# A change to a kernel

A Trainium2 kernel in raw Bass. Each change is traced through the code before it is run; then its result is given, and at the end why.

## The inputs

From the reference program:

~~~python
D_MODEL = 1024
BATCH = 1
SEQ = 512
DEPTH = 1
HEAD_DIM = 64
FOX_HEADS = 6
FOX_WIDTH = FOX_HEADS * HEAD_DIM
POOL_GROUPS = 4
POOL_GROUP_DIM = 64
POOL_WINDOWS = (2, 4, 8, 16)
POOL_WIDTH = POOL_GROUPS * POOL_GROUP_DIM
NSA_HEADS = 6
NSA_KV_HEADS = 2
NSA_REP = NSA_HEADS // NSA_KV_HEADS
NSA_WIDTH = NSA_HEADS * HEAD_DIM
KV_WIDTH = NSA_KV_HEADS * HEAD_DIM
N_BRANCH = 3
CMP_LEN = 32
CMP_STRIDE = 16
CMP_HIDDEN = 256
SEL_BLOCK = 64
SEL_TOPN = 16
WINDOW = 512
FORCE_SCORE = 1.0e4
Q_BLOCK = 128
MIX_WIDTH = FOX_WIDTH + POOL_WIDTH + NSA_WIDTH
IN_SPLITS = (FOX_WIDTH, FOX_WIDTH, FOX_WIDTH, FOX_HEADS, POOL_WIDTH, NSA_WIDTH,
             KV_WIDTH, KV_WIDTH, KV_WIDTH, KV_WIDTH, KV_WIDTH, KV_WIDTH, NSA_HEADS * N_BRANCH)
IN_WIDTH = 3 * FOX_WIDTH + FOX_HEADS + POOL_WIDTH + NSA_WIDTH + 6 * KV_WIDTH + NSA_HEADS * N_BRANCH
MEM_LEN = 256
MEM_HEADS = 4
MEM_HEAD_DIM = D_MODEL // MEM_HEADS
N_GROUPS = 4
EXPERTS_PER_GROUP = 4
FINE_TOP_K = 2
EXPERT_FF = 512
~~~

The reference program's inputs, by name, type and shape:

~~~text
x: float32 [1, 512, 1024]
mem: float32 [1, 256, 1024]
mix_norm_g: float32 [1, 1024]
w_in: float32 [1, 1024, 2584]
fox_forget_b: float32 [1, 6]
pool_w: float32 [1, 4, 64, 64]
pool_scale: float32 [1, 256]
cmp_pe_k: float32 [1, 32, 64]
cmp_pe_v: float32 [1, 32, 64]
cmp_w1_k: float32 [1, 2048, 256]
cmp_w2_k: float32 [1, 256, 64]
cmp_w1_v: float32 [1, 2048, 256]
cmp_w2_v: float32 [1, 256, 64]
nsa_gate_b: float32 [1, 18]
w_out: float32 [1, 1024, 1024]
xattn_norm_g: float32 [1, 1024]
mem_norm_g: float32 [1, 1024]
xattn_wq: float32 [1, 1024, 1024]
xattn_wk: float32 [1, 1024, 1024]
xattn_wv: float32 [1, 1024, 1024]
xattn_wo: float32 [1, 1024, 1024]
ffn_norm_g: float32 [1, 1024]
router_coarse_w: float32 [1, 1024, 4]
router_coarse_b: float32 [1, 4]
router_fine_w: float32 [1, 1024, 16]
router_fine_b: float32 [1, 16]
exp_w_gate: float32 [1, 16, 1024, 512]
exp_w_up: float32 [1, 16, 1024, 512]
exp_w_down: float32 [1, 16, 512, 1024]
final_norm_g: float32 [1024]
~~~

## The kernel

This version passes the check below. Parts that the changes do not touch are left out, as marked.

~~~python
import concourse.bass as bass
from concourse import mybir
from contextlib import ExitStack
F32 = mybir.dt.float32
F32R = mybir.dt.float32r
BF16 = mybir.dt.bfloat16
I32 = mybir.dt.int32
ALU = mybir.AluOpType
ACT = mybir.ActivationFunctionType
AX = mybir.AxisListType
P = 128
D = 1024
KD = D // P
T = 512
NT = T // P
DH = 64
FOX_H = 6
NSA_H = 6
NSA_G = 2
NSA_R = NSA_H // NSA_G
FOX_W = FOX_H * DH
POOL_W = 256
# ... lines 23 to 25 left out
SMALL_W = FOX_H + 3 * NSA_H
CMP_LEN, CMP_STRIDE = 32, 16
N_CMP = T // CMP_STRIDE - 1
CMP_PAD = 32
CMP_HID = 256
MEM = 256
MT = MEM // P
MEM_H = 4
NEXP = 16
NGRP = 4
# ... lines 36 to 39 left out
ROUT_W = NGRP + NEXP
PIECE = 2048
RAW = 3
CPART = 1024
SPLIT = 2
MRAW, MSPLIT = 6, 3
# ... lines 46 to 52 stand in the diff
    names = ["fq", "fk", "fv", "ff", "pool", "nq", "kcm", "vcm", "ksl", "vsl", "kwn", "vwn", "gate"]
    widths = [FOX_W, FOX_W, FOX_W, FOX_H, POOL_W, NSA_W] + [KV_W] * 6 + [3 * NSA_H]
# ... lines 55 to 59 left out
def build(nc, A, C, out):
    O = offsets()
    with ExitStack() as ctx:
        def sb(name, shape, dt=F32):
            return ctx.enter_context(nc.sbuf_tensor(name, shape, dt))
        def sem(name):
            return ctx.enter_context(nc.semaphore(name))
        def dram(name, shape, dt=F32):
# ... lines 68 to 71 left out
        with nc.sbuf_tensor("ahi", [P, KD, T], F32R) as ahi, nc.sbuf_tensor("alo", [P, KD, T], F32R) as alo:
# ... lines 73 to 79 left out
        with nc.sbuf_tensor("cw_hi", [P, CPART], F32R) as cw_hi, nc.sbuf_tensor("cw_lo", [P, CPART], F32R) as cw_lo:
            pass
        gbc = sb("gbc", [P, D])
        tok = sb("tok", [P, 4, D])
# ... lines 84 to 93 stand in the diff
        gT = sb("gT", [P, 2, 2, 2 * N_CMP])
        pcon = sb("pcon", [P, 2, 17])
        pscale_t = sb("pscale_t", [P, 2])
        bias24 = sb("bias24", [P, SMALL_W])
        rbias = sb("rbias", [P, ROUT_W])
        half = sb("half", [P, 1])
        stat = sb("stat", [P, 3, 20])
# ... lines 101 to 115 left out
        ps = [ctx.enter_context(nc.psum_tensor(f"ps{i}", [P, 512], F32)) for i in range(8)]
# ... lines 117 to 143 left out
        X, at = carve(0, NT, D)
# ... lines 145 to 150 left out
        H3, at = carve(NT * D + KD * (T + MEM), NT, D)
# ... lines 152 to 155 left out
        KG = [tok[:, 2 + b, :].rearrange("p (g t) -> p g t", g=NSA_G) for b in range(2)]
        Pr = [work[:, 512 * b:512 * b + 512] for b in range(3)] + [tok[:, 0, 0:512]]
        PTr = [work[:, 1536 + 512 * b:2048 + 512 * b] for b in range(2)] + [tok[:, 0, 512:1024]]
        tri = work[:, 0:T]
        vwT = tok[:, 3, 0:T]
        cw_raw = tok[:, 1, :]
# ... lines 162 to 169 stand in the diff
        Ub, Sa, Sb = (work[:, UW * b:UW * (b + 1)] for b in range(3))
        pooled = work[:, 3 * UW:3 * UW + 2 * T].rearrange("p (f t) -> p f t", f=2)
        identb, maskb, maskc, sut, ones = (bfc[:, P * b:P * (b + 1)] for b in range(5))
        invw, corr, pscale = pcon[:, :, 0:1], pcon[:, :, 1:17], pscale_t[:, :].unsqueeze(2)
# ... lines 174 to 190 left out
        win, wout = A["w_in"][0], A["w_out"][0]
# ... lines 192 to 194 left out
        KEY = {}
# ... lines 196 to 200 left out
        def two(key, w, c0, eng="act"):
# ... lines 202 to 219 left out
        def quarter(key, w, b, tiles, eng):
            src = w[512 * (b % 2):512 * (b % 2 + 1), 512 * (b // 2):512 * (b // 2 + 1)]
# ... lines 222 to 233 left out
        ND = len(pieces)
        NMP = ND + 4
        ORDER = sorted(KEY, key=KEY.get)
        of_piece = [[g for g, x in enumerate(groups) if x[0] == n] for n in range(ND)]
# ... lines 238 to 260 left out
        def moe_full(m):
            i = m % RING
            if i < RAW:
                return raw_full[(ND + i) % RAW], raw_need[ND - RAW + i] + 16 * (m // RING + 1)
            return rawx_full[i - RAW], 16 * (m // RING + 1)
        def moe_split(m):
            i = m % MSPLIT
# ... lines 268 to 274 stand in the diff
        UN = []
        for i in range(NT):
            UN += [(i, "c", g, 0) for g in range(NSA_G)] + [(i, "f", h, i + 1) for h in range(FOX_H)]
            UN += [(i, b, h, i + 1) for h in range(NSA_H) for b in "sw"]
        UX = [(i, "x", h, MT) for i in range(NT) for h in range(MEM_H)]
# ... lines 280 to 313 left out
        PA = Phase("A", UN, 0)
        PX = Phase("X", UX, 72)
# ... lines 316 to 320 left out
        evac = {"act": sem("evac_act"), "dve": sem("evac_dve")}
        ident_in = sem("ident_in")
        const_in = sem("const_in")
        const2_in = sem("const2_in")
        small_in = sem("small_in")
# ... lines 326 to 333 left out
        h_done = sem("h_done")
        ntp_done = sem("ntp_done")
        ntp_hi = sem("ntp_hi")
        ntp_lo = sem("ntp_lo")
        half_set = sem("half_set")
        bf_done = sem("bf_done")
        sm_hi = sem("sm_hi")
        sm_lo = sem("sm_lo")
        smallT_mm = sem("smallT_mm")
        zT_done = sem("zT_done")
        rows_zero = sem("rows_zero")
        small_mm = sem("small_mm")
# ... lines 346 to 381 left out
        x_in = [sem(f"x_in{t}") for t in range(NT)]
        dch = sem("dve_chain")
# ... lines 384 to 389 stand in the diff
        onehot_done = sem("onehot_done")
# ... lines 391 to 415 left out
        NX, NM, N2, N3, N4 = 0, NT, NT + MT, 2 * NT + MT, 3 * NT + MT
        block = ctx.enter_context(nc.Block())
        def wait_consumed(eng, n):
            eng.wait_ge(grp_done, of_piece[n][-1] + 1)
        @block.sync
        def _(sp):
            def load_piece(n):
                if n >= RAW:
                    sp.wait_ge(lo_done, n - RAW + 1)
                for c0, src in pieces[n]:
                    w = src.shape[2]
                    dst = raw[:, n % RAW, :].rearrange("p (k n) -> p k n", k=src.shape[1])[:, :, c0:c0 + w]
                    sp.dma_start(dst, src).then_inc(raw_full[n % RAW], 16)
            x_t = A["x"][0].rearrange("(t p) d -> t p d", p=P)
            m_t = A["mem"][0].rearrange("(t p) d -> t p d", p=P)
            sp.dma_start(X[:, 0, :], x_t[0]).then_inc(x_first[0], 16)
            sp.dma_start(gbc[:, :], A["mix_norm_g"].to_broadcast([P, D])).then_inc(gain_full, 16)
            load_piece(0)
            for t in range(1, NT):
                sp.dma_start(X[:, t, :], x_t[t]).then_inc(x_first[t], 16)
            load_piece(1)
# ... lines 437 to 445 stand in the diff
                else:
                    sp.wait_ge(ntp_done, 2 * NT)
# ... lines 448 to 453 stand in the diff
                    sp.wait_ge(cum_done, 2)
# ... lines 455 to 460 left out
            sp.wait_ge(PA.scores_done, PA.sidx[last_fox] + 1)
            for t in range(NT):
                sp.dma_start(X[:, t, :], x_t[t]).then_inc(x_in[t], 16)
            load_piece(KEY["out2"])
            sp.wait_ge(PA.pv_done, len(UN))
# ... lines 466 to 470 left out
            def load_expert(w, e, half_, m):
                src = w[bass.ds(e, 1), :, :].rearrange("e (p k) f -> p (e k f)", p=P)
                src = src[:, PIECE * half_:PIECE * (half_ + 1)]
                sp.dma_start(moe_raw(m), src).then_inc(moe_full(m)[0], 16)
            for m, (w, e) in enumerate(((wg, 0), (wg, 0), (wu, 0), (wu, 0), (wg, 1), (wg, 1))):
                if m < RAW:
                    sp.wait_ge(lo_done, ND + m - RAW + 1)
                else:
                    sp.wait_ge(grp_done, of_piece[KEY["xo0"]][0] + 1)
                load_expert(w, e, m % 2, m)
            for t in range(NT):
                sp.wait_ge(evac["dve"], evacs(of_piece[ND - 1][t], "dve"))
                sp.dma_start(xod[t * P:(t + 1) * P, :], X[:, t, :]).then_inc(xo_out, 16)
                sp.wait_ge(h_done, N3 + t + 1)
# ... lines 485 to 493 stand in the diff
                sp.wait_ge(h3_out[t], 16)
# ... lines 495 to 499 left out
            def load_turn(j, m0, loads):
                for i, (w, e) in enumerate(loads):
                    sp.wait_ge(lo_done, 6 * (j - 2) + (ND + i + 1))
# ... lines 503 to 525 left out
        def _(pool):
# ... lines 527 to 530 left out
            def rms(q):
# ... lines 532 to 535 left out
                pool.tensor_tensor(stat[:, 2, q:q + 1], stat[:, 1, q:q + 1], half[:, :], ALU.pow).then_inc(rms_done, 1)
            for q in range(NT):
                rms(q)
            pool.dma_start(tri, C["tri"]).then_inc(const_in, 16)
            pool.dma_start(bias24[:, 0:FOX_H], A["fox_forget_b"].to_broadcast([P, FOX_H])).then_inc(const_in, 16)
# ... lines 541 to 546 stand in the diff
            for kv, c in enumerate("kv"):
                pool.dma_start(w2[:, kv, :, :], A[f"cmp_w2_{c}"][0].rearrange("(k p) n -> p k n", p=P))\
                    .then_inc(const2_in, 16)
            pool.wait_ge(pad_done, 1)
            for g in range(4):
                lo = DH * (g % 2)
                pool.dma_start(wpool[lo:lo + DH, g // 2, lo:lo + DH], A["pool_w"][0, g]).then_inc(const2_in, 16)
            pool.dma_start(tabs[:, :], C["tabs"]).then_inc(const2_in, 16)
            pool.dma_start(rbias[:, 0:NGRP], A["router_coarse_b"].to_broadcast([P, NGRP])).then_inc(const2_in, 16)
            pool.dma_start(rbias[:, NGRP:], A["router_fine_b"].to_broadcast([P, NEXP])).then_inc(const2_in, 16)
            pool.wait_ge(h_done, NT)
# ... lines 558 to 582 left out
            def add():
# ... lines 584 to 622 left out
        def _(act):
            a = nc.scalar
            chain = [0]
            def link(ins):
                chain[0] += 1
                ins.then_inc(ach, 1)
                act.wait_ge(ach, chain[0])
            act.dma_start(ident[:, :], C["ident"]).then_inc(ident_in, 16)
            g_x, g_m, g_f, g_o = (A[n] for n in ("xattn_norm_g", "mem_norm_g", "ffn_norm_g", "final_norm_g"))
            def split(n):
# ... lines 633 to 635 left out
                a.activation(whi[:, n % SPLIT, :], raw[:, n % RAW, :], ACT.Copy).then_inc(hi_done, 1)
            def split_expert(m, h=None):
                full, need = moe_full(m)
                act.wait_ge(full, need if h is None else 16 * h + need)
# ... lines 640 to 652 stand in the diff
                for b in range(2):
                    act.wait_ge(ntp_done, 2 * q + b + 1)
                    src = ps[4 + 2 * (q % 2) + b][:, :].rearrange("p (k t) -> p k t", k=4)
                    a.activation(dst[:, 4 * b:4 * b + 4, t * P:(t + 1) * P], src, ACT.Copy).then_inc(ntp_hi, 1)
            def part_hi(i):
                if i == 0:
                    act.wait_ge(h_done, NX + NT)
                act.wait_ge(cw_in, 16 * (i + 1))
                act.wait_ge(cw_used, i)
                a.activation(cw_hi[:, :], cw_raw, ACT.Copy).then_inc(cw_hi_done, 1)
# ... lines 663 to 670 left out
            def evacuate(n):
                key = ORDER[n]
                for g in of_piece[n]:
                    _, kind, idx, c0, w, eng = groups[g]
                    if eng != "act":
                        continue
                    act.wait_ge(grp_done, g + 1)
                    b = ps[bank_of[g]]
                    if key == "fq0":
                        ins = heads_out(Qf, 2 * idx, b, DH ** -0.5)
                    elif key == "fk0":
                        ins = heads_out(Kf, 2 * idx, b, 1.0)
                    elif key in ("fq1", "fk1"):
                        kv = key == "fk1"
                        if idx == 0:
                            ins = heads_out(Kf if kv else Qf, 4, b, 1.0 if kv else DH ** -0.5)
                        else:
                            ins = compress_in(int(kv), b)
                    elif key == "nq0":
                        ins = heads_out(Qn, 2 * idx, b, DH ** -0.5)
                    elif key == "nq1":
                        ins = heads_out(Qn, 4, b, DH ** -0.5) if idx == 0 else heads_out(Ks, 0, b, 1.0)
                    elif key == "fv0":
                        ins = a.activation(Vf[:, idx, 0:256], b[:, 0:256], ACT.Copy)
                    elif key == "fv1":
                        a.activation(Vf[:, idx, 256:384], b[:, 0:P], ACT.Copy)
                        ins = a.activation(Vs[:, idx, :], b[:, P:2 * P], ACT.Copy)
                    elif key == "win":
                        ins = heads_out(Kw, 0, b, 1.0) if idx else a.activation(vwT, b[:, :], ACT.Copy)
                    elif key[:2] == "mk":
                        ins = a.activation(KTm[:, 2 * int(key[2]) + idx, :], b[:, 0:MEM], ACT.Copy)
                    elif key[:2] == "mv":
                        c = 512 * (int(key[2]) // 2)
                        ins = a.activation(Vm[:, idx, c:c + 512], b[:, :], ACT.Copy)
                    else:
                        assert key[:2] == "xq"
                        ins = a.activation(QTx[:, 2 * int(key[2]) + idx, :], b[:, :], ACT.Copy,
                                           scale=(D // MEM_H) ** -0.5)
                    ins.then_inc(evac["act"], 1)
                    i = part_after.get((key, idx), NPART) + 1
                    if i < NPART:
                        part_hi(i)
            def split_after(n):
                if n + SPLIT < ND:
                    split(n + SPLIT)
                else:
                    split_expert(n + SPLIT - ND)
# ... lines 718 to 729 left out
            norm_hi(NX + 1, ahi, 1)
            square_x(3)
            norm_hi(NX + 2, ahi, 2)
# ... lines 733 to 741 stand in the diff
            part_hi(0)
# ... lines 743 to 748 stand in the diff
            act.wait_ge(zexp_done, 1)
            a.activation(zz[:, 3, :, 0:FOX_H], zz[:, 2, :, 0:FOX_H], ACT.Ln, bias=1.0).then_inc(zexp_done, 1)
            dense(4)
            act.wait_ge(cum_mm, 1)
            a.activation(cumr[:, 0, :], ps[5][0:FOX_H, :], ACT.Copy).then_inc(cum_done, 1)
            a.activation(cumr[:, 1, :], ps[5][0:FOX_H, :], ACT.Copy, scale=-1.0).then_inc(cum_done, 1)
            for n in range(4, KEY["out0"]):
# ... lines 756 to 758 left out
                if key in ("fk0", "nq1"):
# ... lines 760 to 762 left out
                    a.activation(gsum[:, kv, :], ps[6 + kv][64:64 + NB, 0:CMP_HID], ACT.Copy).then_inc(gpart_done, 1)
# ... lines 764 to 786 left out
            def attention(ph):
                for k in range(ph.steps):
# ... lines 789 to 798 left out
                    if ph.has(u):
                        i, kind, h, nb = ph.units[u]
                        act.wait_ge(ph.tp_done, u + 1)
                        if u >= len(PTr):
                            act.wait_ge(ph.pv_done, u - len(PTr) + 1)
                        rows_, w = (NSA_R * CMP_PAD, P) if kind == "c" else (P, P * nb)
                        a.activation(PTr[u % len(PTr)][0:rows_, 0:w], ps[3 + u % 2][0:rows_, 0:w], ACT.Copy)\
                            .then_inc(ph.pt_done, 1)
                    for r, i, fb in ph.rounds(k):
                        act.wait_ge(ph.ot_done, r + 1)
# ... lines 809 to 817 stand in the diff
            for t in range(MT):
                q = NM + t
                act.wait_ge(mem_in[t], 16)
                act.wait_ge(PA.ot_done, 2 * NT)
# ... lines 822 to 825 left out
            act.wait_ge(h_done, NM + MT)
            act.dma_start(gbc[:, :], g_x.to_broadcast([P, D])).then_inc(gain_full, 16)
            dense(KEY["out2"])
            dense(KEY["out3"])
            for t in range(NT):
                act.wait_ge(evac["dve"], evacs(of_piece[KEY["out3"]][t], "dve"))
# ... lines 832 to 836 left out
            act.wait_ge(h_done, N3)
            act.dma_start(gbc[:, :], g_f.to_broadcast([P, D])).then_inc(gain_full, 16)
            for n in range(KEY["mv0"], KEY["xo0"]):
                dense(n)
            attention(PX)
            for n in range(KEY["xo0"], ND):
                dense(n)
# ... lines 844 to 857 stand in the diff
            a.activation(R[:, 96:112], R[:, 80:96], ACT.Exp).then_inc(r_exp, 1)
            act.wait_ge(r_step, 2)
            a.activation(R[:, 392:396], R[:, 388:392], ACT.Exp).then_inc(r_exp, 1)
            def xg_hi_out(n):
                for b in range(2):
                    act.wait_ge(xg_tp, n + b + 1)
                    a.activation(xghi[:, 4 * b:4 * b + 4, :], ps[2 + b][:, 0:4 * CHUNK].rearrange("p (k t) -> p k t", k=4),
                                 ACT.Copy).then_inc(xg_hi, 1)
# ... lines 866 to 869 left out
            def he_hi_out(n):
                act.wait_ge(he_tp, n)
                a.activation(hehi, ps[6][:, 0:KF * CHUNK].rearrange("p (k t) -> p k t", k=KF), ACT.Copy).then_inc(he_hi, 1)
# ... lines 873 to 876 left out
            split_expert(2)
            xg_hi_out(0)
            split_expert(3)
# ... lines 880 to 888 stand in the diff
                at, j = MRAW * r, 2 * h + (1 + r)
                base = RING * h + (at + 4)
                split_expert(at + 7, h)
                split_expert(at + 8, h)
# ... lines 893 to 919 left out
        def _(dve):
# ... lines 921 to 926 left out
            def link(ins):
                dve.wait_ge(dch, mark(ins))
            link(v.memset(wpool[:, :, :], 0.0))
            for kv in range(2):
# ... lines 931 to 936 stand in the diff
                                ALU.subtract).then_inc(lo_done, 1)
            def split_expert(m, h=None):
                n = ND + m + 1
                dve.wait_ge(hi_done, n if h is None else RING * h + n)
                hi, lo = moe_split(m)
                v.tensor_tensor(lo, moe_raw(m), hi.bitcast(F32), ALU.subtract).then_inc(lo_done, 1)
# ... lines 943 to 950 stand in the diff
                if N3 <= q < N4:
                    dst, src, gain = dst.rearrange("t (k q) -> t q k", k=KD), by_lane(src), by_lane(gain)
                v.scalar_tensor_tensor(dst, src, stat[:, 2, q:q + 1], gain, ALU.mult, ALU.mult).then_inc(h_done, 1)
            def norm_lo(q, dst, hi, t):
                for b in range(2):
                    dve.wait_ge(ntp_hi, 2 * q + b + 1)
                    src = ps[4 + 2 * (q % 2) + b][:, :].rearrange("p (k t) -> p k t", k=4)
                    sl = (slice(None), slice(4 * b, 4 * b + 4), slice(t * P, (t + 1) * P))
                    v.tensor_tensor(dst[sl], src, hi[sl].bitcast(F32), ALU.subtract).then_inc(ntp_lo, 1)
            def part_lo(i):
                dve.wait_ge(cw_hi_done, i + 1)
                v.tensor_tensor(cw_lo[:, :], cw_raw, cw_hi[:, :].bitcast(F32), ALU.subtract).then_inc(cw_lo_done, 1)
            def pool_tile(f, bank):
                v.tensor_copy(Ub[:, 16:UW], bank[:, :]).then_inc(evac["dve"], 1)
                dve.wait_ge(evac["dve"], f + 1)
                lo_w = POOL_WINDOWS[2 * f]
                src, dst = Ub, Sa
                width = 1
                spans = {}
                while width < POOL_WINDOWS[2 * f + 1]:
# ... lines 971 to 975 left out
                    src, dst = dst, (Sb if dst is Sa else Sa)
# ... lines 977 to 987 left out
            def compress_blocks(kv):
# ... lines 989 to 993 left out
                for g in range(NSA_G):
                    src = KG[kv][:, g, :]
# ... lines 996 to 1006 left out
            def evacuate(n, only=range(NT)):
                key = ORDER[n]
                for g in of_piece[n]:
                    _, kind, idx, c0, w, eng = groups[g]
                    if idx not in only:
                        continue
                    if eng != "dve":
                        continue
                    dve.wait_ge(grp_done, g + 1)
                    b = ps[bank_of[g]]
                    if key == "pool":
                        pool_tile(idx, b)
                    else:
                        c = 512 * (int(key[-1]) // 2)
                        if key == "out1":
                            dve.wait_ge(x_in[idx], 16)
                        v.tensor_tensor(X[:, idx, c:c + 512], b[:, :], X[:, idx, c:c + 512], ALU.add)\
                            .then_inc(evac["dve"], 1)
            def split_after(n):
                if n + SPLIT < ND:
                    split(n + SPLIT)
                else:
                    split_expert(n + SPLIT - ND)
# ... lines 1030 to 1035 left out
            for t in range(NT):
                norm(NX + t, X[:, t, :], tok[:, t, :])
                norm_lo(NX + t, alo, ahi, t)
                if t == 0:
# ... lines 1040 to 1058 stand in the diff
                bb = bias24[:, :].unsqueeze(1).to_broadcast([P, NT, SMALL_W])
                link(v.tensor_tensor(zz[:, 0, :, :], z4, bb, ALU.add))
                link(v.tensor_scalar(zz[:, 1, :, :], zz[:, 0, :, :], -1.0, None, ALU.mult))
# ... lines 1062 to 1069 left out
            dve.wait_ge(const2_in, 16 * N_CONST2)
# ... lines 1071 to 1122 left out
            def attention(ph):
                marks = {}
                for k in range(ph.steps):
# ... lines 1126 to 1139 left out
                    if ph.has(u):
# ... lines 1141 to 1147 left out
                        if kind == "c":
                            w = NSA_R * DH
                            c0 = FOX_W + POOL_W + h * w
# ... lines 1151 to 1156 left out
                        else:
                            c0 = FOX_W + POOL_W + h * DH
                            dve.wait_ge(dch, marks[("g", u)])
                            dve.wait_ge(ph.o_done, u)
                            v.scalar_tensor_tensor(ot[:, c0:c0 + DH], b[:, 0:DH], coef[:, c:c + 1], ot[:, c0:c0 + DH],
                                                   ALU.mult, ALU.add).then_inc(ph.o_done, 1)
                    u = k - 1
                    if ph.score(u) and ph.units[u][1] in "sw":
# ... lines 1165 to 1168 left out
                        marks[("g", u)] = mark(v.tensor_tensor(coef[:, c:c + 1], rden[:, c:c + 1], gate, ALU.mult))
                    for r, i, fb in ph.rounds(k):
                        dve.wait_ge(ph.ot_hi, r + 1)
# ... lines 1172 to 1180 stand in the diff
                norm(NM + t, tok[:, t, :])
            dense(KEY["out1"])
            for t in range(MT):
                norm_lo(NM + t, memlo, memhi, t)
# ... lines 1185 to 1195 left out
            attention(PX)
            v.memset(tok[:, 0, :], 0.0).then_inc(zero_done, 1)
# ... lines 1198 to 1222 stand in the diff
            bc4 = [P, NT, 4]
            v.tensor_tensor(sh, Lc, cm.to_broadcast(bc4), ALU.subtract).then_inc(r_step, 1)
            def first_max(src, at, top):
# ... lines 1226 to 1251 left out
            v.tensor_tensor(ohb, R[:, 400:464], R[:, 464:528], ALU.add).then_inc(onehot_done, 1)
# ... lines 1253 to 1264 left out
            link(v.tensor_copy(rank, ps[1][:, 0:NT * NEXP].rearrange("p (t e) -> p t e", t=NT)))
            link(v.tensor_copy(cnt, ps[2][:, 0:NEXP]))
# ... lines 1267 to 1272 stand in the diff
            link(v.tensor_copy(R[:, 620:636], nov[0]))
            cur = 0
# ... lines 1275 to 1308 left out
            for b in range(2):
                m = slice(NT * b, NT * (b + 1))
                v.tensor_tensor(B[:, m, 0, :], B[:, m, 2, :], tokid.unsqueeze(2).to_broadcast([P, NT, NLIST]),
                                ALU.mult).then_inc(hot_done, 1)
            v.tensor_tensor(B[:, :, 1, :], B[:, :, 2, :], R[:, 548:556].unsqueeze(2).to_broadcast(bl), ALU.mult)\
                .then_inc(hot_done, 1)
            v.tensor_tensor(at_slot, siota.unsqueeze(1).to_broadcast([P, NC, CHUNK]),
                            R[:, 1092:1100].unsqueeze(2).to_broadcast([P, NC, CHUNK]), ALU.is_equal).then_inc(hot_done, 1)
            def xg_lo_out(n):
                for b in range(2):
                    dve.wait_ge(xg_hi, n + b + 1)
# ... lines 1320 to 1325 stand in the diff
            v.scalar_tensor_tensor(ltok[0:CHUNK, :], none, dummy[0:CHUNK, :], found[:, 0:NLIST], ALU.mult, ALU.add).then_inc(list_done, 1)
            v.tensor_copy(lwt[0:CHUNK, :], found[:, NLIST:2 * NLIST]).then_inc(list_done, 1)
            split_expert(2)
# ... lines 1329 to 1344 left out
            def gated(n_silu, n_used, n_tp=None):
                dve.wait_ge(silu_done, n_silu)
                dve.wait_ge(used, n_used)
                if n_tp is not None:
                    dve.wait_ge(he_tp, n_tp)
                lanes = "s (q k) -> s q k"
                v.tensor_tensor(he.rearrange("s (k q) -> s q k", k=KF), sg.rearrange(lanes, k=KF),
                                ps[1][0:CHUNK, :].rearrange(lanes, k=KF), ALU.mult).then_inc(he_done, 1)
            def he_lo_out(n):
                dve.wait_ge(he_hi, n)
                v.tensor_tensor(helo, ps[6][:, 0:KF * CHUNK].rearrange("p (k t) -> p k t", k=KF), hehi.bitcast(F32),
# ... lines 1356 to 1366 stand in the diff
                at, j = MRAW * r, 2 * h + (1 + r)
                for m in (7, 8, 9, 10):
                    split_expert(at + m, h)
                gated(j + 1, RING * h + (at + 8), j)
# ... lines 1371 to 1386 left out
        def _(pe):
            mm = nc.tensor.matmul
            def three(out_, ahi_, alo_, bhi_, blo_, first, last):
                mm(out_, ahi_, bhi_, start=first, stop=False)
                mm(out_, ahi_, blo_, start=False, stop=False)
                return mm(out_, alo_, bhi_, start=False, stop=last)
            def part(i):
                kv, q = i // 4, i % 4
                bank = ps[6 + kv]
# ... lines 1396 to 1408 left out
            def dense(n):
# ... lines 1410 to 1414 left out
                for g in of_piece[n]:
                    _, kind, idx, c0, w, eng = groups[g]
                    if before_bank[g] is not None:
                        e = groups[before_bank[g]][5]
                        pe.wait_ge(evac[e], evacs(before_bank[g], e))
                    bank = ps[bank_of[g]]
                    if ORDER[n] in ("out0", "xo0"):
                        pe.wait_ge((PA if ORDER[n] == "out0" else PX).ot_lo, 2 * (idx + 1))
                    if kind == "H":
                        tc = slice(idx * P, (idx + 1) * P)
                        h4, l4 = (x[:, n % SPLIT, :].rearrange("p (k n) -> p k n", k=KF) for x in (whi, wlo))
                        for k in range(KF):
                            kk = KF * c0 + k
# ... lines 1428 to 1433 stand in the diff
                            wc = slice(c0, c0 + P)
                            ins = three(bank[:, 0:nt], hi[:, k, wc], lo[:, k, wc], xh[:, k, :], xl[:, k, :],
                                        k == 0, k == KD - 1)
                        else:
                            tc = slice(idx * P, (idx + 1) * P)
                            if n == 0 and k == 0:
                                pe.wait_ge(ntp_lo, 2 * (idx + 1))
# ... lines 1441 to 1447 left out
                    if (ORDER[n], idx) == ("pool", 0):
                        pe.wait_ge(gelu_done, 2)
                        for m in range(4):
                            w = 2 * N_CMP
                            ins = nc.tensor.transpose(ps[6][:, w * m:w * (m + 1)],
                                                      gtok[:, m // 2, P * (m % 2):P * (m % 2 + 1)], ident[0:w, 0:w])
# ... lines 1454 to 1460 stand in the diff
                    for m in range(4):
                        c = (4 * b + m) * P
                        ins = nc.tensor.transpose(ps[4 + 2 * (q % 2) + b][:, m * P:(m + 1) * P],
                                                  src[:, c:c + P], ident[:, :])
                    ins.then_inc(ntp_done, 1)
            pe.wait_ge(ident_in, 16)
# ... lines 1467 to 1486 stand in the diff
            pe.wait_ge(const_in, 16 * N_CONST)
            for t in range(NT):
                ins = mm(ps[5][0:FOX_H, t * P:T], zz[:, 4, t, 0:FOX_H], tri[:, 0:T - t * P],
                         start=(t == 0), stop=(t == NT - 1))
            ins.then_inc(cum_mm, 1)
            for n in range(5, KEY["out0"]):
                dense(n)
                if ORDER[n] == "pool":
                    pe.wait_ge(gT_done, 1)
                    pe.wait_ge(const2_in, 16 * N_CONST2)
# ... lines 1497 to 1505 left out
                if ORDER[n] == "fv1":
# ... lines 1507 to 1509 left out
                    for b in range(2):
# ... lines 1511 to 1514 left out
                        for r in range(NSA_R):
                            for i in range(NT):
                                c0 = w * i + CMP_PAD * r
# ... lines 1518 to 1529 left out
            def attention(ph):
                for k in range(ph.steps):
                    if ph.score(k):
                        i, kind, h, nb = ph.units[k]
                        s = ph.sidx[k]
                        bank = ps[s % 3]
# ... lines 1536 to 1549 left out
                    if ph.has(u):
                        i, kind, h, nb = ph.units[u]
                        bank = ps[3 + u % 2]
# ... lines 1553 to 1566 left out
                    if ph.has(u):
                        i, kind, h, nb = ph.units[u]
                        bank = ps[5 + u % 2]
# ... lines 1570 to 1599 left out
            pe.wait_ge(evac["dve"], evacs(of_piece[KEY["out0"]][0] - 1, "dve"))
# ... lines 1601 to 1609 left out
            pe.wait_ge(ntp_lo, 2 * (NM + MT))
# ... lines 1611 to 1613 left out
            for n in range(KEY["mv0"], KEY["xo0"]):
                if ORDER[n] == "xq0":
                    pe.wait_ge(ntp_lo, 2 * N3)
                dense(n)
            pe.wait_ge(evac["act"], evacs(of_piece[KEY["xo0"]][0] - 1, "act"))
# ... lines 1619 to 1632 stand in the diff
                for s in range(t + 1):
                    ins = mm(ps[1][:, NEXP * t:NEXP * (t + 1)], ones if s < t else sut, ohb[:, s, :],
                             start=(s == 0), stop=(s == t))
            ins.then_inc(rank_mm, 1)
# ... lines 1637 to 1642 stand in the diff
                    c = (4 * b + m) * P
                    for t in range(NT):
                        ins = mm(ps[2 + b][:, m * CHUNK:(m + 1) * CHUNK], H3[:, t, c:c + P], first_hot[:, t, :],
# ... lines 1646 to 1718 left out
_INS = ["x", "mem", "mix_norm_g", "w_in", "fox_forget_b", "pool_w", "cmp_w1_k", "cmp_w2_k", "cmp_w1_v",
# ... lines 1720 to 1748 left out
def kernel(**inputs):
# ... lines 1750 to 1757 left out
        return nc.dram_tensor(name, a.shape, mybir.dt.from_np(a.dtype), kind="ExternalInput").ap()
    A = {n: give(f"in_{n}", _np.asarray(inputs[n])) for n in _INS}
# ... lines 1760 to 1768 left out
~~~

## The check

Each version is built for the chip and then run in the instruction-level simulator with its race detector on. The run must end, and the outputs must be finite and agree with the reference within bounds. A version can fail by a data race, a semaphore race, a deadlock, NaN or inf, wrong values, a read of memory that it has not written, or a refusal by the build. The simulator fills memory that was never written with NaN and refuses most reads of bytes that still belong to an earlier tile. The race detector takes semaphore waits and drains, with what follows from them, as order. Queue order serves between TensorE's matmuls and transposes, except in the row-tile case below; on another engine it does not order a compute instruction's write after an earlier compute instruction's read, whatever the distance. It also counts as data races, when nothing orders them, two engines on one PSUM bank and 32-partition quadrant, reads included; two matmuls from different row tiles of one tiling mode into one bank and quadrant; and two Pool instructions in which different Q7 cores both read or both write the same 16 partitions, the cores being counted from each operand's start partition. A wait on an engine's compute instruction covers its earlier compute instructions. Most reads of SBUF or PSUM bytes last written under another tensor's name are refused, padding included.

## Change 1, to the kernel above

~~~diff
--- before.py
+++ after.py
@@ -46,7 +46,7 @@
 RING = 2 * MRAW
 DRING = 4
 CHUNK = 96
-N_CONST, N_CONST2 = 5, 12
+N_CONST, N_CONST2 = 6, 12
 MAXCH = NEXP + (2 * T) // CHUNK + 1
 NLIST = MAXCH + 1
 def offsets():
@@ -84,10 +84,11 @@
         work = sb("work", [P, 2624])
         ident = sb("ident", [P, P])
         bfc = sb("bfc", [P, 5 * P], BF16)
-        wsm_hi = sb("wsm_hi", [P, KD, SMALL_W], F32R)
-        wsm_lo = sb("wsm_lo", [P, KD, SMALL_W], F32R)
-        wrt_hi = sb("wrt_hi", [P, KD, ROUT_W], F32R)
-        wrt_lo = sb("wrt_lo", [P, KD, ROUT_W], F32R)
+        wsm2 = sb("wsm2", [P, KD, 2 * SMALL_W], F32R)
+        wrt2 = sb("wrt2", [P, KD, 2 * ROUT_W], F32R)
+        gf = sb("gf", [P, KD])
+        fold_s = sb("fold_s", [2 * SMALL_W, SMALL_W])
+        fold_r = sb("fold_r", [2 * ROUT_W, ROUT_W])
         w2 = sb("w2", [P, 2, 2, DH])
         pe2 = sb("pe2", [P, 2, 16])
         wpool = sb("wpool", [P, 2, P])
@@ -162,8 +163,8 @@
         gtok = work[0:2 * N_CMP, 0:2 * CMP_HID].rearrange("p (k n) -> p k n", k=2)
         wsm = work[:, 1800:1800 + KD * SMALL_W].rearrange("p (k c) -> p k c", k=KD)
         wrt = work[:, 2000:2000 + KD * ROUT_W].rearrange("p (k c) -> p k c", k=KD)
-        zT = work[0:SMALL_W, 1280:1280 + T]
-        rT = work[0:ROUT_W, 2080:2080 + T]
+        zT = work[0:2 * SMALL_W, 1280:1280 + T]
+        rT = work[0:2 * ROUT_W, 2080:2080 + T]
         UW = T + 16
         bf_stage = work[:, 640:640 + 5 * P]
         cumr = work[0:FOX_H, 1600:1600 + 2 * T].rearrange("p (b t) -> p b t", b=2)
@@ -268,7 +269,6 @@
             if i < SPLIT:
                 return whi[:, (ND + i) % SPLIT, :], wlo[:, (ND + i) % SPLIT, :]
             return s2_hi[:, :], s2_lo[:, :]
-        LATE_K = 58
         LATE_SPLITS = (KEY["win"], ND - 2, ND - 1)
         def evacs(g, eng):
             return sum(x[5] == eng for x in groups[:g + 1])
@@ -384,6 +384,8 @@
         ach = sem("act_chain")
         route_mm = sem("route_mm")
         rT_done = sem("rT_done")
+        scaled_done = sem("router_scaled")
+        fold_done = sem("fold_done")
         logits_done = sem("logits_done")
         r_step = sem("r_step")
         r_exp = sem("r_exp")
@@ -437,9 +439,6 @@
             load_piece(2)
             sp.dma_start(wsm[:, :, 0:FOX_H], cols(win, O["ff"], FOX_H)).then_inc(small_in, 16)
             sp.dma_start(wsm[:, :, FOX_H:SMALL_W], cols(win, O["gate"], 3 * NSA_H)).then_inc(small_in, 16)
-            for w, c0 in ((A["router_coarse_w"][0], 0), (A["router_fine_w"][0], NGRP)):
-                src = w.rearrange("(p k) n -> p k n", p=P)
-                sp.dma_start(wrt[:, :, c0:c0 + src.shape[2]], src).then_inc(small_in, 16)
             def load_part(i):
                 if i:
                     sp.wait_ge(cw_lo_done, i)
@@ -448,6 +447,10 @@
                 sp.dma_start(cw_raw.rearrange("p (j n) -> p j n", j=4), cmp_w[i // 4][i % 4]).then_inc(cw_in, 16)
             for n in range(3, KEY["out0"]):
                 load_piece(n)
+                if n == 3:
+                    for w, c0 in ((A["router_coarse_w"][0], 0), (A["router_fine_w"][0], NGRP)):
+                        src = w.rearrange("(k p) n -> p k n", p=P)
+                        sp.dma_start(wrt[:, :, c0:c0 + src.shape[2]], src).then_inc(small_in, 16)
                 for i in {4: (0,), 6: (1,), 7: (2, 3), 8: (4, 5), 9: (6, 7)}.get(n, ()):
                     load_part(i)
                 if n == 9:
@@ -485,9 +488,10 @@
                 sp.dma_start(h3d[t * P:(t + 1) * P, :], H3[:, t, :]).then_inc(h3_out[t], 16)
             sp.wait_ge(xo_out, 16 * NT)
             sp.wait_ge(h_done, N4)
+            sp.wait_ge(ntp_done, 2 * N4)
             for m in (6, 7):
                 load_expert(wu, 1, m % 2, m)
-            sp.wait_ge(route_mm, 1)
+            sp.wait_ge(route_mm, 2)
             for m in (8, 9):
                 load_expert(wd, 0, m % 2, m)
             for t in range(NT):
@@ -541,6 +545,7 @@
             pool.dma_start(bias24[:, FOX_H:], A["nsa_gate_b"].to_broadcast([P, 3 * NSA_H])).then_inc(const_in, 16)
             for kv, c in enumerate("kv"):
                 pool.dma_start(pe2[:, kv, :], A[f"pe_{c}"]).then_inc(const_in, 16)
+            pool.dma_start(gf[:, :], A["ffn_norm_g"].rearrange("a (k p) -> p (a k)", p=P)).then_inc(const_in, 16)
             pool.dma_start(bf_stage, C["bf"]).then_inc(const2_in, 16)
             pool.dma_start(pcon[:, :, :], C["pool"]).then_inc(const2_in, 16)
             pool.dma_start(pscale_t[:, :], A["pscale"]).then_inc(const2_in, 16)
@@ -640,13 +645,13 @@
                 if m < SPLIT:
                     wait_consumed(act, ND + m - SPLIT)
                 elif m < MSPLIT:
-                    act.wait_ge(route_mm, 1)
+                    act.wait_ge(route_mm, 2)
                 else:
                     free = m - MSPLIT + 1
                     act.wait_ge(used, free if h is None else RING * h + free)
                 a.activation(moe_split(m)[0], moe_raw(m), ACT.Copy).then_inc(hi_done, 1)
             def square(q, src, dst=None):
-                if NT <= q < N4:
+                if NT <= q < N3:
                     act.wait_ge(ntp_done, 2 * (q - 1))
                 a.activation(tok[:, 2 + q % 2, :] if dst is None else dst, src, ACT.Square, accum_out=stat[:, 0, q:q + 1]).then_inc(ss_done, 1)
             def norm_hi(q, dst, t):
@@ -733,9 +738,8 @@
             split(1)
             norm_hi(NX + 3, ahi, 3)
             dense(0)
-            act.wait_ge(small_in, 16 * 4)
-            a.activation(wsm_hi[:, :, :], wsm[:, :, :], ACT.Copy).then_inc(sm_hi, 1)
-            a.activation(wrt_hi[:, :, :], wrt[:, :, :], ACT.Copy).then_inc(sm_hi, 1)
+            act.wait_ge(small_in, 16 * 2)
+            a.activation(wsm2[:, :, 0:SMALL_W], wsm[:, :, :], ACT.Copy).then_inc(sm_hi, 1)
             dense(1)
             act.wait_ge(f_done, 1)
             a.activation(blk[0][:, :, 0:NB], Fb.rearrange("p a b c -> p a (b c)"), ACT.Copy).then_inc(fhi_done, 1)
@@ -743,6 +747,8 @@
             dense(2)
             act.wait_ge(f_done, 2)
             a.activation(blk[1][:, :, 0:NB], Fb.rearrange("p a b c -> p a (b c)"), ACT.Copy).then_inc(fhi_done, 1)
+            act.wait_ge(scaled_done, 1)
+            a.activation(wrt2[:, :, 0:ROUT_W], wrt[:, :, :], ACT.Copy).then_inc(sm_hi, 1)
             dense(3)
             act.wait_ge(z_done, 1)
             a.activation(zz[:, 2, :, :], zz[:, 1, :, :], ACT.Exp).then_inc(zexp_done, 1)
@@ -809,9 +815,8 @@
                         src = ph.ot_bank(r)[:, 0:P * len(fb)].rearrange("p (k t) -> p k t", k=len(fb))
                         a.activation(ahi[:, fb[0]:fb[0] + len(fb), i * P:(i + 1) * P], src, ACT.Copy)\
                             .then_inc(ph.ot_hi, 1)
-                    if ph is PA and k == LATE_K:
-                        split_after(KEY["win"])
             attention(PA)
+            split_after(KEY["win"])
             act.wait_ge(h_done, NM)
             act.dma_start(gbc[:, :], g_m.to_broadcast([P, D])).then_inc(gain_full, 16)
             dense(KEY["out0"])
@@ -844,14 +849,23 @@
             act.wait_ge(zero_done, 1)
             act.dma_start(h3d[T:T + P, :], tok[:, 0, :]).then_inc(zero_out, 16)
             act.dma_start(xod[T:T + P, :], tok[:, 0, :]).then_inc(zero_out, 16)
+            def square_last(t):
+                act.wait_ge(evac["dve"], evacs(of_piece[ND - 1][t], "dve"))
+                square(N3 + t, X[:, t, :], H3[:, t, :])
+            def router_out(b):
+                act.wait_ge(route_mm, b + 1)
+                a.activation(rT[:, 2 * P * b:2 * P * (b + 1)], ps[b][0:2 * ROUT_W, 0:2 * P], ACT.Copy).then_inc(rT_done, 1)
+            act.wait_ge(PX.pv_done, len(UX))
+            for t in range(3):
+                square_last(t)
             for t in range(NT):
-                act.wait_ge(evac["dve"], evacs(of_piece[ND - 1][t], "dve"))
-                square(N3 + t, X[:, t, :])
-                if t:
-                    norm_hi(N3 + t - 1, ahi, t - 1)
-            norm_hi(N3 + NT - 1, ahi, NT - 1)
+                norm_hi(N3 + t, ahi, t)
+            router_out(0)
+            square_last(3)
+            router_out(1)
             split_after(ND - 2)
             split_after(ND - 1)
+            act.wait_ge(h_done, N4)
             act.dma_start(gbc[:, :], g_o.rearrange("(a n) -> a n", a=1).to_broadcast([P, D])).then_inc(gain_full, 16)
             R = work[:, 0:2048]
             act.wait_ge(r_step, 1)
@@ -880,9 +894,9 @@
             split_expert(4)
             silu(2, 1)
             split_expert(5)
-            split_expert(6)
             xg_hi_out(2)
             he_hi_out(1)
+            split_expert(6)
             act.wait_ge(route_done, 1)
             pairs = act.value_load(etab[0:1, MAXCH:MAXCH + 1], min_val=NEXP // 2 - 1, max_val=(MAXCH - 3) // 2)
             def turn(h, r, last):
@@ -931,6 +945,9 @@
                 v.memset(blk[kv][:, :, NB:64].bitcast(F32), 0.0).then_inc(pad_zero, 1)
             link(v.memset(Vc[0:NSA_R * CMP_PAD, :, :], 0.0))
             v.memset(Kc[:, :, :], 0.0).then_inc(pad_done, 1)
+            dve.wait_ge(ident_in, 16)
+            for s, n in ((fold_s, SMALL_W), (fold_r, ROUT_W)):
+                v.tensor_tensor(s[:, :], ident[0:2 * n, 0:n], ident[0:2 * n, n:2 * n], ALU.add).then_inc(fold_done, 1)
             def split(n):
                 dve.wait_ge(hi_done, n + 1)
                 v.tensor_tensor(wlo[:, n % SPLIT, :], raw[:, n % RAW, :], whi[:, n % SPLIT, :].bitcast(F32),
@@ -943,8 +960,6 @@
             def by_lane(ap):
                 return ap.rearrange("t (q k) -> t q k", k=KD)
             def norm(q, src, dst=None):
-                if q == N3:
-                    dve.wait_ge(PX.pv_done, len(UX))
                 dve.wait_ge(rms_done, q + 1)
                 dst = tok[:, 2 + q % 2, :] if dst is None else dst
                 gain = gbc[:, :]
@@ -1040,19 +1055,23 @@
                     split(0)
             split(1)
             dense(0)
-            dve.wait_ge(sm_hi, 2)
-            v.tensor_tensor(wsm_lo[:, :, :], wsm[:, :, :], wsm_hi[:, :, :].bitcast(F32), ALU.subtract).then_inc(sm_lo, 1)
-            v.tensor_tensor(wrt_lo[:, :, :], wrt[:, :, :], wrt_hi[:, :, :].bitcast(F32), ALU.subtract).then_inc(sm_lo, 1)
+            dve.wait_ge(sm_hi, 1)
+            v.tensor_tensor(wsm2[:, :, SMALL_W:], wsm[:, :, :], wsm2[:, :, 0:SMALL_W].bitcast(F32), ALU.subtract)\
+                .then_inc(sm_lo, 1)
             dense(1)
             dve.wait_ge(smallT_mm, 1)
-            v.tensor_copy(zT, ps[5][0:SMALL_W, :]).then_inc(zT_done, 1)
+            v.tensor_copy(zT, ps[5][0:2 * SMALL_W, :]).then_inc(zT_done, 1)
             dve.wait_ge(const_in, 16 * N_CONST)
             compress_blocks(0)
             compress_lo(0)
             part_lo(0)
             compress_blocks(1)
             dense(2)
+            dve.wait_ge(small_in, 16 * 4)
+            v.tensor_tensor(wrt, wrt, gf[:, :].unsqueeze(2).to_broadcast([P, KD, ROUT_W]), ALU.mult).then_inc(scaled_done, 1)
             compress_lo(1)
+            dve.wait_ge(sm_hi, 2)
+            v.tensor_tensor(wrt2[:, :, ROUT_W:], wrt, wrt2[:, :, 0:ROUT_W].bitcast(F32), ALU.subtract).then_inc(sm_lo, 1)
             def gate_logits():
                 dve.wait_ge(small_mm, 1)
                 z4 = ps[4][:, 0:NT * SMALL_W].rearrange("p (t c) -> p t c", t=NT)
@@ -1172,9 +1191,8 @@
                         src = ph.ot_bank(r)[:, 0:P * len(fb)].rearrange("p (k t) -> p k t", k=len(fb))
                         sl = (slice(None), slice(fb[0], fb[0] + len(fb)), slice(i * P, (i + 1) * P))
                         v.tensor_tensor(alo[sl], src, ahi[sl].bitcast(F32), ALU.subtract).then_inc(ph.ot_lo, 1)
-                    if ph is PA and k == LATE_K:
-                        split_after(KEY["win"])
             attention(PA)
+            split_after(KEY["win"])
             dense(KEY["out0"])
             dve.wait_ge(gain_full, 32)
             for t in range(MT):
@@ -1198,25 +1216,26 @@
             for n in range(KEY["xo0"], ND - 1):
                 dense(n)
             dve.wait_ge(gain_full, 64)
+            def norm_last(t):
+                norm(N3 + t, X[:, t, :], H3[:, t, :])
             evacuate(ND - 1, (0, 1))
-            for t in range(NT):
-                norm(N3 + t, X[:, t, :], H3[:, t, :])
-                if t + 2 < NT:
-                    evacuate(ND - 1, (t + 2,))
-                if t:
-                    norm_lo(N3 + t - 1, alo, ahi, t - 1)
-            norm_lo(N3 + NT - 1, alo, ahi, NT - 1)
+            norm_last(0)
+            evacuate(ND - 1, (2,))
+            norm_last(1)
+            norm_lo(N3, alo, ahi, 0)
+            evacuate(ND - 1, (3,))
+            for t in range(1, NT):
+                norm_lo(N3 + t, alo, ahi, t)
+            norm_last(2)
+            norm_last(3)
             R = work[:, 0:2048]
             def r3(at, c, t=NT):
                 return R[:, at:at + t * c].rearrange("p (t c) -> p t c", t=t)
-            split_after(ND - 2)
-            split_after(ND - 1)
             L = r3(0, ROUT_W)
-            dve.wait_ge(route_mm, 1)
-            v.tensor_copy(rT, ps[3][0:ROUT_W, :]).then_inc(rT_done, 1)
             dve.wait_ge(logits_done, 1)
-            link(v.tensor_tensor(L, ps[0][:, 0:NT * ROUT_W].rearrange("p (t c) -> p t c", t=NT),
-                                 rbias[:, :].unsqueeze(1).to_broadcast([P, NT, ROUT_W]), ALU.add))
+            link(v.tensor_tensor(L, ps[2][:, 0:NT * ROUT_W].rearrange("p (t c) -> p t c", t=NT),
+                                 stat[:, 2, N3:N4].unsqueeze(2).to_broadcast([P, NT, ROUT_W]), ALU.mult))
+            link(v.tensor_tensor(L, L, rbias[:, :].unsqueeze(1).to_broadcast([P, NT, ROUT_W]), ALU.add))
             Lc, Lf = L[:, :, 0:NGRP], L[:, :, NGRP:]
             sh, ex, cm = r3(80, 4), r3(96, 4), r3(112, 1)
             link(v.tensor_reduce(R[:, 112:116], Lc, AX.X, ALU.max))
@@ -1267,6 +1286,7 @@
             for t in range(NT):
                 v.tensor_scalar(first_hot[:, t, :], siota, rank[:, t, 0:1], R[:, 636 + t:637 + t],
                                 ALU.is_equal, ALU.mult).then_inc(first_done, 1)
+            split_after(ND - 2)
             link(v.tensor_scalar(nov[0], cnt, float(CHUNK), None, ALU.is_gt))
             for c in range(2, -(-T // CHUNK)):
                 link(v.scalar_tensor_tensor(nov[0], cnt, float(CHUNK * c), nov[0], ALU.is_gt, ALU.add))
@@ -1320,6 +1340,7 @@
                     v.tensor_tensor(xglo[:, 4 * b:4 * b + 4, :], ps[2 + b][:, 0:4 * CHUNK].rearrange("p (k t) -> p k t", k=4),
                                     xghi[:, 4 * b:4 * b + 4, :].bitcast(F32), ALU.subtract).then_inc(xg_lo, 1)
             xg_lo_out(0)
+            split_after(ND - 1)
             dve.wait_ge(list_mm, 1)
             none, found = tok[0:CHUNK, 1, 0:NLIST], ps[7][0:CHUNK, :]
             link(v.tensor_scalar(none, found[:, 2 * NLIST:3 * NLIST], -1.0, 1.0, ALU.mult, ALU.add))
@@ -1356,11 +1377,11 @@
                                 ALU.subtract).then_inc(he_lo, 1)
             split_expert(3)
             split_expert(4)
+            gated(1, 4)
+            xg_lo_out(2)
             split_expert(5)
-            gated(1, 4)
+            he_lo_out(1)
             split_expert(6)
-            xg_lo_out(2)
-            he_lo_out(1)
             dve.wait_ge(route_done, 1)
             pairs = dve.value_load(etab[0:1, MAXCH:MAXCH + 1], min_val=NEXP // 2 - 1, max_val=(MAXCH - 3) // 2)
             def turn(h, r, last):
@@ -1428,6 +1449,8 @@
                             ins = three(bank[:, :], xh[:, kk, tc], xl[:, kk, tc], h4[:, k, :], l4[:, k, :],
                                         kk == 0, kk == KD - 1)
                         ins.then_inc(grp_done, 1)
+                        if (ORDER[n], idx) == ("xo3", 2):
+                            norm_transposes(N3, X[:, 0, :])
                         continue
                     for k in range(KD):
                         if kind == "F":
@@ -1454,7 +1477,10 @@
                         ins.then_inc(gT_mm, 1)
             def norm_transposes(q, src=None):
                 src = tok[:, 2 + q % 2, :] if src is None else src
-                pe.wait_ge(h_done, q + 1)
+                if q < N3:
+                    pe.wait_ge(h_done, q + 1)
+                else:
+                    pe.wait_ge(evac["dve"], evacs(of_piece[ND - 1][q - N3], "dve"))
                 if q >= 2:
                     pe.wait_ge(ntp_lo, 2 * (q - 1))
                 for b in range(2):
@@ -1467,20 +1493,25 @@
             norm_transposes(NX, tok[:, 0, :])
             dense(0)
             dense(1)
-            def narrow(bank, w_hi, w_lo, n):
+            def narrow(bank, w2, n, t0, w):
                 for k in range(KD):
-                    ins = three(bank[0:n, 0:T], w_hi[:, k, :], w_lo[:, k, :], ahi[:, k, :], alo[:, k, :],
-                                k == 0, k == KD - 1)
+                    x_hi, x_lo = ahi[:, k, t0:t0 + w], alo[:, k, t0:t0 + w]
+                    if k == KD - 1:
+                        mm(bank[0:n, 0:w], w2[:, k, 0:n], x_lo, start=False, stop=False)
+                    ins = mm(bank[0:2 * n, 0:w], w2[:, k, :], x_hi, start=(k == 0), stop=(k == KD - 1))
+                    if k < KD - 1:
+                        mm(bank[0:n, 0:w], w2[:, k, 0:n], x_lo, start=False, stop=False)
                 return ins
-            def to_tokens(bank, src, n):
+            def to_tokens(bank, src, fold, n):
                 for t in range(NT):
-                    ins = nc.tensor.transpose(bank[:, t * n:(t + 1) * n], src[:, t * P:(t + 1) * P], ident[0:n, 0:n])
+                    ins = mm(bank[:, t * n:(t + 1) * n], src[:, t * P:(t + 1) * P], fold[:, :], start=True, stop=True)
                 return ins
             pe.wait_ge(sm_lo, 1)
-            narrow(ps[5], wsm_hi, wsm_lo, SMALL_W).then_inc(smallT_mm, 1)
+            narrow(ps[5], wsm2, SMALL_W, 0, T).then_inc(smallT_mm, 1)
             dense(2)
             pe.wait_ge(zT_done, 1)
-            to_tokens(ps[4], zT, SMALL_W).then_inc(small_mm, 1)
+            pe.wait_ge(fold_done, 2)
+            to_tokens(ps[4], zT, fold_s, SMALL_W).then_inc(small_mm, 1)
             dense(3)
             dense(4)
             pe.wait_ge(lf_done, 1)
@@ -1619,14 +1650,15 @@
             attention(PX)
             for n in range(KEY["xo0"], ND):
                 dense(n)
-            for t in range(NT):
-                norm_transposes(N3 + t, H3[:, t, :])
-            pe.wait_ge(ntp_lo, 2 * N4)
+            for t in range(1, NT):
+                norm_transposes(N3 + t, X[:, t, :])
             pe.wait_ge(sm_lo, 2)
             pe.wait_ge(evac["dve"], evacs(len(groups) - 1, "dve"))
-            narrow(ps[3], wrt_hi, wrt_lo, ROUT_W).then_inc(route_mm, 1)
-            pe.wait_ge(rT_done, 1)
-            to_tokens(ps[0], rT, ROUT_W).then_inc(logits_done, 1)
+            for b in range(2):
+                pe.wait_ge(ntp_lo, 2 * (N3 + 2 * b + 2))
+                narrow(ps[b], wrt2, ROUT_W, 2 * P * b, 2 * P).then_inc(route_mm, 1)
+            pe.wait_ge(rT_done, 2)
+            to_tokens(ps[2], rT, fold_r, ROUT_W).then_inc(logits_done, 1)
             pe.wait_ge(onehot_done, 1)
             ohb = work[:, 2048:2080].bitcast(BF16).rearrange("p (t e) -> p t e", t=NT)
             for t in range(NT):
@@ -1637,6 +1669,7 @@
             for s in range(NT):
                 ins = mm(ps[2][:, 0:NEXP], ones, ohb[:, s, :], start=(s == 0), stop=(s == NT - 1))
             ins.then_inc(rank_mm, 1)
+            pe.wait_ge(h_done, N4)
             pe.wait_ge(first_done, NT)
             for b in range(2):
                 for m in range(4):
~~~

### Trace

1. Hunks in order.
- N_CONST goes 5 to 6.
- wsm_hi/lo and wrt_hi/lo become wsm2 [P,8,48] and wrt2 [P,8,40]; gf, fold_s [48,24] and fold_r [40,20] are new.
- zT and rT double their rows.
- LATE_K goes, and `split_after(KEY["win"])` follows attention(PA).
- scaled_done and fold_done are new.
- SP: the router weight DMAs move after load_piece(3) and use "(k p)"; the wait `ntp_done, 2 * N4` is added; route_mm is awaited at 2.
- Pool: the gf DMA on const_in.
- ACT: small_in is awaited at 32; wrt2 hi comes later; the last norm's squares go into H3; router_out reads ps[0] and ps[1]; split_expert(6) moves.
- DVE: folds, scaling of wrt, new last-norm order, logits from ps[2] times stat, splits moved.
- PE: raw X is transposed, the first tile inside xo3; narrow and to_tokens are rewritten; h_done is awaited before the gather.

2. Router algebra. Is the feature order consistent? Transposes of X[:, t, :] give feature k*128+p on partition p, chunk k. The weights use "(k p) n -> p k n" and gf uses "a (k p) -> p (a k)", so all three agree. H3 keeps its by_lane layout for the experts. Logits are rstd times x·(g w), then bias: `stat[:, 2, N3:N4]` is multiplied in before rbias is added. This is algebraically the old value.

3. narrow for n=24, k=0: 48 rows of w2 against x_hi with start, then 24 rows against x_lo. At k=7 the x_lo product comes first and the 48-row one stops. Rows 0..23 hold hi·hi + hi·lo, rows 24..47 lo·hi. Could accumulate bits be wrong? The starting matmul covers quadrants 0 and 1, and per the Trainium skill's PSUM page first_mm clears the bank over the written quadrants and the write sets them. The smaller writes touch quadrant 0 on columns already set, so they add. For n=20 the same holds with 40 rows.

4. Folds. fold_s = ident[0:48,0:24] + ident[0:48,24:48], so src.T @ fold_s adds row j and row j+24. The read follows `dve.wait_ge(ident_in, 16)`, and PE waits for fold_done 2. The shapes agree.

5. Semaphore small_in. SP issues wsm's two DMAs, each `.then_inc(small_in, 16)`. Next comes load_piece(3), where n=3 ≥ RAW, so `sp.wait_ge(lo_done, 1)`; then two router DMAs, again `.then_inc(small_in, 16)`. ACT now has `act.wait_ge(small_in, 16 * 2)` before reading wsm; it used to wait for 64, all four.
Question: can the router increments arrive before ACT's wait has been satisfied by the wsm ones? For that SP must pass lo_done ≥ 1. That increment is DVE's split(0), which waits `hi_done` 1, from ACT's split(0), which reads piece 0 of raw. The printed norm work that precedes DVE's split(0) depends on X, not on wsm. Nothing in this chain waits for small_in.
ACT reaches the small_in wait only after dense(0), later than split(0). So the third and fourth DMAs may be issued and may increment while the first two are still in flight.

6. Does same-queue issue close it? All four are on SP. The DMA page of the Trainium skill says completion is not FIFO per issuing engine, and that two in-flight DMAs sharing one semaphore can fill each other's count. Value 32 can therefore be made of one wsm DMA and one router DMA, or partial increments of several.
load_part does not intervene: it is first called at n=4, after the router DMAs. Its ntp_done wait is irrelevant here. No printed line orders the router increments after ACT's wait. The wait at 32 can be met by different increments. This stands as a finding. The bytes behind it, wsm, would then be read possibly before landing, as a consequence of the same fault.

7. wrt scaling. DVE waits small_in 64, the full total, so that wait is sound. ACT's wrt2 hi follows scaled_done; DVE's lo follows sm_hi 2. Is cumr (work columns 1600..2623, rows 0..5) overwriting wrt at 2000..2159 too soon? ACT writes it after cum_mm; PE sends that after lf_done, and the printed DVE stream has consumed sm_hi 2 before gate_logits. lf_done's producer is left out, but the forget gate input comes through that later chain.

8. Last norm, cycles. PE after xo3 idx 2 waits for evacuation of idx 0. DVE evacuates 0 and 1, norm 0 needs square 0, then evac 2, norm 1. ACT squares 0, 1, 2 and then does norm_hi for 10 to 13. Transposes use banks 4,5 for q=10, 6,7 for 11, then 4,5 again after ntp_lo 22. DVE's norm_lo(N3) precedes evac 3, which transpose 13 needs; it requires only norm_hi(N3), already feasible. router_out(0) needs ntp_lo 24, square 3 follows, router_out(1) needs 28. No cycle appears.
Are banks 4 and 5 free of dense groups at q=10? bank_of is left out, so this is not decided here.

9. ahi overwrite: norm_hi(N3) writes columns 0..127, read last by xo3 idx 0, which precedes the transpose on PE; `act.wait_ge(ntp_done, ...)` covers it. Tiles 1 to 3 are transposed after dense(ND-1). H3 scratch squares follow `PX.pv_done`; norm's write follows rms_done. X is overwritten by expert loads only after h_done N4 and ntp_done 2*N4.

10. PSUM in the router: narrow waits for all DVE evacuations; ACT drains ps[0], ps[1]; PE waits rT_done 2 before ps[2]. The rank matmuls into ps[1] follow rT_done 2 and those into ps[2] follow onehot_done, after DVE's logits read.

11. Moved splits: ACT's hi copies of experts 0 and 1 wait only for their inputs, and DVE does the lo halves later in the same order, m=0, 1, 2. ACT's split_expert(2) does not need lo of 0 or 1. No cycle shows in the printed lines. The small growth in SBUF is about 0.2 KiB per partition.

12. Weighing: the arithmetic, the bank use as printed and the progress of queues hold. The partial wait on small_in, with two more DMAs on the same semaphore released by an unrelated lo_done, is the one fault, and it is structural rather than dependent on values. A data race on wsm follows from it, but the ambiguous wait itself is met first. The forecast is a semaphore race on small_in.

Verdict before the run: it fails with a semaphore race (chance of passing: 12 in 100).

### Result

The version was refused by the build.

~~~text
ValueError: Your last dimension for in_ffn_norm_g ap.ap=[[1, 128], [128, 8]] isn't contiguous! This results in O(n) DMAs for 1 element each. Fix or silence with `dma_start(..., allow_slow_non_contiguous=True)` or `with nc.allow_non_contiguous_dma(reason=...)`, which add [1, 1] padding
  line 1799, in kernel: build(nc, A, C, out)
  line 529, in build: @block.gpsimd
  line 548, in _: pool.dma_start(gf[:, :], A["ffn_norm_g"].rearrange("a (k p) -> p (a k)", p=P)).then_inc(const_in, 16)
~~~

## Trying a fix

The message refuses the source of Pool's `gf` DMA: `[[1, 128], [128, 8]]` puts partition p at step 1 and chunk k at step 128, so the last dimension is eight separate elements. The change set this off with `rearrange("a (k p) -> p (a k)", p=P)`, needed because the raw X transposes take features k*128+p. A repair has to supply eight adjacent gains per partition, feature p*8+k, without silencing the refusal. The router weights and only the last norm's transposes must then use that order too, or products mix features. Separately, step 5's finding on `small_in` stands behind this build error: the router DMAs wait only for `lo_done`, so they are ordered after neither ACT's wait at 32 nor the wsm increments. They need their own semaphore.

~~~diff
--- before.py
+++ after.py
@@ -386,4 +386,5 @@
         rT_done = sem("rT_done")
         scaled_done = sem("router_scaled")
+        router_w_in = sem("router_w_in")
         fold_done = sem("fold_done")
         logits_done = sem("logits_done")
@@ -450,6 +451,6 @@
                 if n == 3:
                     for w, c0 in ((A["router_coarse_w"][0], 0), (A["router_fine_w"][0], NGRP)):
-                        src = w.rearrange("(k p) n -> p k n", p=P)
-                        sp.dma_start(wrt[:, :, c0:c0 + src.shape[2]], src).then_inc(small_in, 16)
+                        src = w.rearrange("(p k) n -> p k n", p=P)
+                        sp.dma_start(wrt[:, :, c0:c0 + src.shape[2]], src).then_inc(router_w_in, 16)
                 for i in {4: (0,), 6: (1,), 7: (2, 3), 8: (4, 5), 9: (6, 7)}.get(n, ()):
                     load_part(i)
@@ -546,5 +547,5 @@
             for kv, c in enumerate("kv"):
                 pool.dma_start(pe2[:, kv, :], A[f"pe_{c}"]).then_inc(const_in, 16)
-            pool.dma_start(gf[:, :], A["ffn_norm_g"].rearrange("a (k p) -> p (a k)", p=P)).then_inc(const_in, 16)
+            pool.dma_start(gf[:, :], A["ffn_norm_g"].rearrange("a (p k) -> p (a k)", p=P)).then_inc(const_in, 16)
             pool.dma_start(bf_stage, C["bf"]).then_inc(const2_in, 16)
             pool.dma_start(pcon[:, :, :], C["pool"]).then_inc(const2_in, 16)
@@ -1068,5 +1069,5 @@
             compress_blocks(1)
             dense(2)
-            dve.wait_ge(small_in, 16 * 4)
+            dve.wait_ge(router_w_in, 16 * 2)
             v.tensor_tensor(wrt, wrt, gf[:, :].unsqueeze(2).to_broadcast([P, KD, ROUT_W]), ALU.mult).then_inc(scaled_done, 1)
             compress_lo(1)
@@ -1478,4 +1479,5 @@
             def norm_transposes(q, src=None):
                 src = tok[:, 2 + q % 2, :] if src is None else src
+                src = src.rearrange("p (q k) -> p k q" if q >= N3 else "p (k q) -> p k q", k=KD)
                 if q < N3:
                     pe.wait_ge(h_done, q + 1)
@@ -1486,7 +1488,6 @@
                 for b in range(2):
                     for m in range(4):
-                        c = (4 * b + m) * P
                         ins = nc.tensor.transpose(ps[4 + 2 * (q % 2) + b][:, m * P:(m + 1) * P],
-                                                  src[:, c:c + P], ident[:, :])
+                                                  src[:, 4 * b + m, :], ident[:, :])
                     ins.then_inc(ntp_done, 1)
             pe.wait_ge(ident_in, 16)
~~~

The gain source becomes `[[8, 128], [1, 8]]`, contiguous in its last dimension. Chunk k of a last-norm transpose takes X columns q*8+k, matching row p*8+k of the weights and gains; earlier norms keep their order. `small_in` now ends at 32 and the new semaphore ends at 32, each fully counted. New risks are the transpose's step of eight elements and one more semaphore. The left-out `bank_of` could still hide a clash for the transposes inside xo3, but a pass is more likely. Chance of passing: 70 in 100.

The patched version passed the check.

The run confirms that the build accepts the contiguous `gf` load, and that lane order in the router weights and last-norm transposes gives right values in the simulator; the patched version was not run on a chip. The patch cures the fault and keeps the change's aim. Lane order was one repair, not the only one as the try's "has to" says: eight contiguous rows of 128 gains, loaded and then transposed on the chip, would have kept the order k*128+p. It gives up unit-step column slices in those transposes and spends one more semaphore. The `small_in` split was not tested alone, so the race it closes is not proven by a run.

## Why change 1 failed

The deciding rule comes from the message: in raw Bass `dma_start` refuses a view whose last dimension is not contiguous (a step above 1), unless the call or an enclosing context opts in. The Trainium skill's page "DMA: Bandwidth & Descriptors" gives the cost behind it: a strided last dimension lowers to one descriptor per element, here 128 × 8 = 1024 elements of 4 bytes. The data order itself was right.

The earlier kernel had no `gf` load. Its gain entered through `gbc`, loaded with `to_broadcast`, and its router weights were already in `(p k)` order to match `H3`.

On a chip. The build refuses this version, so no program exists and nothing reaches a chip.

The trace in hindsight. No step tested the `gf` load as a DMA. Step 1 lists "the gf DMA on const_in", and step 2 uses "a (k p) -> p (a k)" only to compare feature order, which it does rightly. It was assumed that a consistent view is also accepted; writing out its steps would have shown a last dimension with step 128, which the builder refuses.

Step 12's "is the one fault" and "the ambiguous wait itself is met first" are therefore false, and so is its forecast of a semaphore race: the build ends on the `gf` load.

The `small_in` fault of steps 5 and 6 follows from the printed lines, but no run showed it. The patched version does not have it: the router loads increment `router_w_in` and DVE waits `dve.wait_ge(router_w_in, 16 * 2)`, leaving ACT's wait for 32 to the two wsm loads.

Step 11 also errs in saying that the hi copies of experts 0 and 1 wait only for their inputs. For `m < SPLIT` the code adds `wait_consumed(act, ND + m - SPLIT)`.

To carry over. When a change adds a DMA through a rearranged view, write out the view's steps and counts: in raw Bass a last dimension with a step above 1 is refused by this builder unless the call or an enclosing context opts in, even where the data order is right.
